# A change to a kernel

A Trainium2 kernel in raw Bass. Each change is traced through the code before it is run; then its result is given, and at the end why.

## The inputs

From the reference program:

~~~python
D_MODEL = 1024
BATCH = 1
SEQ = 256
DEPTH = 2
HEAD_DIM = 64
RET_HEADS = 4
RET_DIM = RET_HEADS * HEAD_DIM
SSD_HEADS = 8
SSD_HEAD_DIM = 64
SSD_INNER = SSD_HEADS * SSD_HEAD_DIM
SSD_GROUPS = 2
SSD_STATE = 64
SSD_CONV = 4
SSD_CONV_DIM = SSD_INNER + 2 * SSD_GROUPS * SSD_STATE
SB_HEADS = 4
SB_DIM = SB_HEADS * HEAD_DIM
D_MIX = RET_DIM + SSD_INNER + SB_DIM
IN_SPLITS = (RET_DIM, RET_DIM, RET_DIM, RET_DIM, SSD_INNER, SSD_CONV_DIM, SSD_HEADS, SB_DIM, SB_DIM, SB_DIM)
D_IN = 4 * RET_DIM + SSD_INNER + SSD_CONV_DIM + SSD_HEADS + 3 * SB_DIM
CHUNK = 128
Q_BLOCK = 128
D_FF = 3584
N_EXPERTS = 8
TOP_K = 2
ROPE_BASE = 10000.0
EPS = 1e-6
N_DENSE = (DEPTH + 1) // 2
N_MOE = DEPTH // 2
kernel_name = 'hybrid_retention_ssd_stickbreaking_moe'
_drawn_inputs = setup_inputs
def setup_inputs(seed: int = 0) -> dict:
    key = jax.random.key(seed)
    ks = jax.random.split(key, 20)
    f32 = jnp.float32
    nrm = lambda k, shape, fan: jax.random.normal(k, shape, f32) * (fan ** -0.5)
    gain = lambda k, shape: 1.0 + 0.02 * jax.random.normal(k, shape, f32)
    dt = jnp.exp(jax.random.uniform(ks[6], (DEPTH, SSD_HEADS), f32) * (math.log(0.1) - math.log(0.001)) + math.log(0.001))
    return {
        'x': jax.random.normal(ks[0], (BATCH, SEQ, D_MODEL), f32),
        'norm1_w': gain(ks[1], (DEPTH, D_MODEL)),
        'w_in': nrm(ks[2], (DEPTH, D_MODEL, D_IN), D_MODEL),
        'ret_norm_w': gain(ks[3], (DEPTH, RET_DIM)),
        'ssd_conv_w': nrm(ks[4], (DEPTH, SSD_CONV, SSD_CONV_DIM), SSD_CONV),
        'ssd_conv_b': 0.01 * jax.random.normal(ks[5], (DEPTH, SSD_CONV_DIM), f32),
        'ssd_dt_bias': dt + jnp.log(-jnp.expm1(-dt)),
        'ssd_a_log': jnp.log(jax.random.uniform(ks[7], (DEPTH, SSD_HEADS), f32, 1.0, 16.0)),
        'ssd_d': gain(ks[8], (DEPTH, SSD_HEADS)),
        'ssd_norm_w': gain(ks[9], (DEPTH, SSD_INNER)),
        'w_out': nrm(ks[10], (DEPTH, D_MIX, D_MODEL), D_MIX),
        'norm2_w': gain(ks[11], (DEPTH, D_MODEL)),
        'ffn_w_gate': nrm(ks[12], (N_DENSE, D_MODEL, D_FF), D_MODEL),
        'ffn_w_up': nrm(ks[13], (N_DENSE, D_MODEL, D_FF), D_MODEL),
        'ffn_w_down': nrm(ks[14], (N_DENSE, D_FF, D_MODEL), D_FF),
        'moe_router': nrm(ks[15], (N_MOE, D_MODEL, N_EXPERTS), D_MODEL),
        'moe_w_gate': nrm(ks[16], (N_MOE, N_EXPERTS, D_MODEL, D_FF), D_MODEL),
        'moe_w_up': nrm(ks[17], (N_MOE, N_EXPERTS, D_MODEL, D_FF), D_MODEL),
        'moe_w_down': nrm(ks[18], (N_MOE, N_EXPERTS, D_FF, D_MODEL), D_FF),
        'final_norm_w': gain(ks[19], (D_MODEL,)),
    }
def setup_inputs(seed=0):
    import zlib
    import numpy as np
    out = dict(_drawn_inputs(seed))
    spreads = {}
    factors = {'ret_norm_w': 3.046, 'ssd_conv_b': 3.13, 'ssd_d': 3.156, 'final_norm_w': 2.837}
    for name, (base, spread) in spreads.items():
        noise = np.random.default_rng([zlib.crc32(name.encode()), seed]).standard_normal(out[name].shape)
        drawn = base * np.exp(spread * noise) if base else spread * noise
        out[name] = jnp.asarray(drawn.astype(out[name].dtype))
    for name, factor in factors.items():
        out[name] = (out[name] * factor).astype(out[name].dtype)
    return out
~~~

## The kernel

This version passes the check below. Parts that the changes do not touch are left out, as marked.

~~~python
from contextlib import ExitStack
import concourse.bass as bass
import numpy as np
from concourse import mybir
F32 = mybir.dt.float32
F32R = mybir.dt.float32r
BF16 = mybir.dt.bfloat16
COMB = [5, 6, 7, 2]
MIXT = [2, 0, 5, 4]
I32 = mybir.dt.int32
ALU = mybir.AluOpType
ACT = mybir.ActivationFunctionType
AX = mybir.AxisListType
P = 128
T = 256
NB = T // P
D = 1024
KD = D // P
LAYERS = 2
HD = 64
RH, SH, BH = 4, 8, 4
SG = 2
TAPS = 4
XT = 6
F = 3584
FC = F // 512
E = 8
EPS = 1e-6
SC = 384
# ... lines 30 to 61 stand in the diff
        if m % HD < HD // 2:
            c[m + HD // 2, C_ROT + m] = -1.0
        else:
            c[m - HD // 2, C_ROT + m] = 1.0
    half = HD // 2
# ... lines 67 to 73 left out
    c[:, C_STRICT:C_STRICT + SC] = np.where(j < i, -1.0, 0.0)
    for h in range(RH):
# ... lines 76 to 86 stand in the diff
                  final_d, const_d, out_d):
    ctx = ExitStack()
    with ctx:
        def sb(name, shape, dt=F32):
            return ctx.enter_context(nc.sbuf_tensor(name, shape, dt))
        def sem(name):
            return ctx.enter_context(nc.semaphore(name))
        raw = sb("raw", [P, RAW, SUB])
        w_hi = sb("w_hi", [P, SPL, SUB], F32R)
        w_lo = sb("w_lo", [P, SPL, SUB], F32R)
        x = sb("x", [P, NB, D])
# ... lines 98 to 103 stand in the diff
        cv = sb("cv", [P, XT, T])
        bqk = sb("bqk", [P, 4, T])
        rv = sb("rv", [P, NB, RH * HD])
        rg = sb("rg", [P, NB, RH * HD])
# ... lines 108 to 115 stand in the diff
        heads8 = sb("heads8", [P, LAYERS, 3, SH])
        small = sb("small", [P, 16, 16])
        rw = sb("rw", [P, KD, E])
        rank_gate = sb("rank_gate", [P, 2, NB, NI])
        cur = sb("cur", [P, 2, NB, 2])
        n_items = sb("n_items", [P, 2], I32)
# ... lines 122 to 130 stand in the diff
        cvf = cv[:].rearrange("p a b -> p (a b)")
# ... lines 132 to 137 stand in the diff
        h2T = flat[:, 0:2048].rearrange("p (k t) -> p k t", k=2 * KD)
        def sm(i, n=16):
# ... lines 140 to 142 left out
        ps = ctx.enter_context(nc.psum_tensor("ps", [P, 8, 512], F32))
        def banks(a, b):
            return ps[:, a:b, :].rearrange("p a n -> p (a n)")
        landed = [sem(f"landed{i}") for i in range(RAW)]
        hi_ready = sem("hi_ready")
        lo_ready = [sem(f"lo_ready{i}") for i in range(RAW)]
        split_used = sem("split_used")
        (x_in, const_in, tables_in, normw0_in, prm_in, normw_in, rw_in, zeros_set, pad_set) = map(
            sem, ("x_in", "const_in", "tables_in", "normw0_in", "prm_in", "normw_in", "rw_in", "zeros_set", "pad_set"))
        (sumsq, rms_ready, rstd_ready, h_ready) = map(sem, ("sumsq", "rms_ready", "rstd_ready", "h_ready"))
        (hT_psum, hT_hi, hT_lo, prm_psum, prm_ready) = map(
            sem, ("hT_psum", "hT_hi", "hT_lo", "prm_psum", "prm_ready"))
# ... lines 155 to 163 left out
        (ret_y, ret_var, ret_std) = map(sem, ("ret_y", "ret_var", "ret_std"))
        (sb_z, sb_ln, sb_sp, sb_log, sb_min, sb_w, sb_wm, sb_y) = map(
            sem, ("sb_z", "sb_ln", "sb_sp", "sb_log", "sb_min", "sb_w", "sb_wm", "sb_y"))
        (mix_ret, mix_ssd, mix_sb, mixT_psum, mixT_hi, mixT_lo, mix_block0, x_mixed) = map(
            sem, ("mix_ret", "mix_ssd", "mix_sb", "mixT_psum", "mixT_hi", "mixT_lo", "mix_block0", "x_mixed"))
        (h2T_psum, h2T_ready, logits, gate_diff, gate_exp, sel_ready, ranks, routed) = map(
            sem, ("h2T_psum", "h2T_ready", "logits", "gate_diff", "gate_exp", "sel_ready", "ranks", "routed"))
        (cur_ready, sel_built, selgT_psum, selgT_ready, gath_psum, gath_hi, gath_lo) = map(
# ... lines 172 to 179 stand in the diff
        def at(pos):
            return pos % 6, pos // 6
        @block.sync
        def _(sp):
            def load(slot, rnd, dst, src):
                if not isinstance(rnd, int) or rnd > 0:
                    sp.wait_ge(lo_ready[slot], rnd)
                sp.dma_start(dst, src).then_inc(landed[slot], 16)
# ... lines 188 to 201 left out
            def item_weights(base_round, wg, wu, wd):
# ... lines 203 to 205 left out
                def gate_up(c, pos, rnd0):
                    for half in range(4):
                        slot, r = at(pos + half)
                        src = (gsrc if half < 2 else usrc)[c, half % 2]
                        load(slot, rnd0 + r, win_view(raw, slot, 512), src)
                def down(c, pos, rnd0):
                    for half in range(2):
                        slot, r = at(pos + half)
                        load(slot, rnd0 + r, raw[:, slot, :].rearrange("p (k n) -> p k n", k=2), dsrc[c, half])
                gate_up(0, 0, base_round)
                with sp.Fori(1, FC) as c:
                    gate_up(c, 4, base_round + (c - 1))
                    down(c - 1, 8, base_round + (c - 1))
# ... lines 219 to 237 stand in the diff
            pool.memset(xbc[:, :, 0:TAPS - 1], 0.0).then_inc(pad_set, 1)
            for l in range(LAYERS):
# ... lines 240 to 260 left out
        def _(act):
            steps = [0]
            def chain(ins):
                steps[0] += 1
                ins.then_inc(act_step, 1)
                act.wait_ge(act_step, steps[0])
# ... lines 267 to 269 left out
            def norm(u, ready, counts):
                nc.scalar.activation(sm(1)[0:1, 4:5], zeros[0:1, 0:1], ACT.Sqrt)
                for b in range(NB):
                    act.wait_ge(ready, counts[b])
                    nc.scalar.activation(hm[:, b, :], x[:, b, :], ACT.Square, accum_out=sm(0)[:, b:b + 1])\
                        .then_inc(sumsq, 1)
                    act.wait_ge(sumsq, 2 * u + b + 1)
                    nc.scalar.activation(sm(1)[:, b:b + 1], sm(0)[:, b:b + 1], ACT.Sqrt, bias=EPS, scale=1.0 / D)\
                        .then_inc(rms_ready, 1)
            def split(g, slot, rnd, n=SUB):
                act.wait_ge(landed[slot], (rnd + 1) * 16)
                if not isinstance(g, int) or g >= SPL:
                    act.wait_ge(split_used, g - (SPL - 1))
                nc.scalar.activation(w_hi[:, slot % SPL, 0:n], raw[:, slot, 0:n], ACT.Copy).then_inc(hi_ready, 1)
            def win_split(l, ci, halves=(0, 1)):
                for half in halves:
                    g = MIX_BASE[l] + 2 * ci + half
                    split(g, g % 6, g // 6, 4 * WIN[ci][2])
# ... lines 288 to 300 stand in the diff
                chunk_done(0)
                act.wait_ge(pad_set, l + 1)
                nc.scalar.activation(xbc[:, 0:4, TAPS - 1:], banks(0, 2).rearrange("p (m t) -> p m t", m=4),
                                     ACT.Copy).then_inc(win_out, 1)
                act.wait_ge(prm_psum, l + 1)
                nc.scalar.activation(prm[:], ps[:, 4, 0:PRM], ACT.Copy).then_inc(prm_ready, 1)
# ... lines 307 to 347 left out
                nc.scalar.activation(rg[:], pv[:, :, 256:512], ACT.Silu).then_inc(win_out, 1)
# ... lines 349 to 351 left out
                nc.scalar.activation(sm(9, 8), sm(9, 8), ACT.Sqrt, bias=EPS, scale=1.0 / HD).then_inc(ret_std, 1)
                chunk_done(6)
                nc.scalar.activation(bv[:].rearrange("p a b -> p (a b)"), ps[:, 0, :], ACT.Copy).then_inc(win_out, 1)
# ... lines 355 to 361 stand in the diff
                nc.scalar.activation(sm(10, 4), sm(10, 4), ACT.Sqrt, bias=EPS, scale=1.0 / 256).then_inc(ssd_rms, 1)
# ... lines 363 to 378 left out
                nc.scalar.activation(hm[:, :, 768:1024], ps[:, 7, :].rearrange("p (b n) -> p b n", b=NB),
                                     ACT.Copy, scale=-1.0).then_inc(mix_sb, 1)
                mixT(2)
                wout_split(l, 3)
# ... lines 383 to 390 stand in the diff
                                         ps[:, 5 + q, :], ACT.Copy).then_inc(gath_hi, 1)
                act.wait_ge(selgT_psum, n + 1)
                nc.scalar.activation(selgT, ps[:, 7, 0:256].rearrange("p (b s) -> p b s", b=NB), ACT.Copy)\
# ... lines 394 to 403 stand in the diff
                        split(g0 + pos, slot, r0 + r)
                    else:
                        split(g0 + pos + (c - 1) * 6, slot, r0 + r + (c - 1))
                def silu():
                    nc.scalar.activation(silu_g, ps[:, 0, :], ACT.Silu).then_inc(silu_done, 1)
                def evac_sT(c):
                    act.wait_ge(sT_psum, it * FC + c + 1)
# ... lines 411 to 417 stand in the diff
                act.wait_ge(split_used, g0 + 2)
                silu()
                sp_(4)
                with act.Fori(1, FC) as c:
# ... lines 422 to 425 left out
                    act.wait_ge(s_ready, it * FC + c)
                    act.wait_ge(split_used, g0 + c * 6)
# ... lines 428 to 430 left out
                    sp_(10, c)
                evac_sT(FC - 1)
# ... lines 433 to 460 stand in the diff
                act.wait_ge(h2T_psum, q + 1)
                nc.scalar.activation(h2T[:, 4 * q:4 * q + 4, :].rearrange("p a b -> p (a b)"), ps[:, q, :], ACT.Copy)\
                    .then_inc(h2T_ready, 1)
            act.wait_ge(gate_diff, 1)
# ... lines 465 to 472 stand in the diff
            V = nc.vector
            def chain(ins):
                steps[0] += 1
                ins.then_inc(dve_step, 1)
                dve.wait_ge(dve_step, steps[0])
            def norm(u):
                if u == 0:
                    dve.wait_ge(normw0_in, 16)
                else:
                    dve.wait_ge(normw_in, 16 * u)
                for b in range(NB):
                    dve.wait_ge(rms_ready, 2 * u + b + 1)
                    V.reciprocal(sm(1)[:, 2 + b:3 + b], sm(1)[:, b:b + 1]).then_inc(rstd_ready, 1)
                    dve.wait_ge(rstd_ready, 2 * u + b + 1)
                    V.scalar_tensor_tensor(hm[:, b, :], x[:, b, :], sm(1)[:, 2 + b:3 + b], normw, ALU.mult, ALU.mult)\
                        .then_inc(h_ready, 1)
            def split(g, slot, n=SUB):
                dve.wait_ge(hi_ready, g + 1)
                V.tensor_tensor(w_lo[:, slot % SPL, 0:n], raw[:, slot, 0:n], w_hi[:, slot % SPL, 0:n].bitcast(F32),
                                ALU.subtract).then_inc(lo_ready[slot], 1)
# ... lines 493 to 496 left out
            def wout_split(l, i):
                g = MIX_BASE[l] + 14 + i
                split(g, g % 6)
# ... lines 500 to 512 stand in the diff
                win_split(l, 2)
# ... lines 514 to 518 left out
                for tap in range(TAPS - 1, -1, -1):
# ... lines 520 to 529 left out
                    if tap == 2:
# ... lines 531 to 537 left out
                        V.scalar_tensor_tensor(sm3(6), sm3(5), -1.0, bc(sm(3, 8).unsqueeze(1), [P, NB, SH]),
                                               ALU.mult, ALU.mult).then_inc(a_ready, 1)
# ... lines 540 to 547 stand in the diff
                dve.wait_ge(rot_psum, l + 1)
                chain(V.tensor_tensor(v4(scr[:, 1, 0:1024]), v4(banks(5, 7)),
                                      bc(cst[:, C_SIN:C_SIN + T].unsqueeze(1), [P, 4, T]), ALU.mult))
                V.tensor_tensor(qkr[:, 0:1024], scr[:, 0, 0:1024], scr[:, 1, 0:1024], ALU.add).then_inc(qk_ready, 1)
# ... lines 552 to 627 left out
                def mixT(q):
                    dve.wait_ge(mixT_hi, 4 * l + q + 1)
                    for k in (2 * q, 2 * q + 1):
                        dst = aT_lo[:, 2 * k:2 * k + 2, :].rearrange("p a b -> p (a b)")
                        hi = aT_hi[:, 2 * k:2 * k + 2, :].rearrange("p a b -> p (a b)").bitcast(F32)
# ... lines 633 to 650 left out
                def add_mixed(b, n):
                    xs = x[:, b, n * 512:(n + 1) * 512]
# ... lines 653 to 661 left out
            def route():
                lg, oh1, oh2, tmp, t2, gts = (sm3(i) for i in (11, 12, 13, 14, 15, 3))
# ... lines 664 to 679 left out
                V.tensor_tensor(lg, oh1, oh2, ALU.add).then_inc(sel_ready, 1)
# ... lines 681 to 686 left out
                for half in range(2):
# ... lines 688 to 695 stand in the diff
                chain(V.tensor_scalar(sm(8, 1), sm(8, 1), float(P), float(E), ALU.is_gt, ALU.mult))
# ... lines 697 to 704 stand in the diff
                dve.wait_ge(cur_ready, n + 1)
                for b in range(NB):
                    V.tensor_scalar(sel[:, b, :], iota, cur[:, 0, b, 1:2], None, ALU.is_equal)
# ... lines 708 to 730 stand in the diff
                    dve.wait_ge(sT_hi, it * FC + c + 1)
                    lo_part(aT_lo[:, 8:12, :], ps[:, 2, :], aT_hi[:, 8:12, :]).then_inc(sT_lo, 1)
                def gate_times_up(c, done):
                    dve.wait_ge(silu_done, it * FC + c + 1)
                    dve.wait_ge(split_used, done)
                    V.tensor_tensor(s_act, ps[:, 1, :], silu_g, ALU.mult).then_inc(s_ready, 1)
# ... lines 737 to 743 stand in the diff
                    lo(6, c)
                    lo(7, c)
                    evac_sT(c - 1)
                    lo(8, c)
# ... lines 748 to 787 stand in the diff
            mm = nc.tensor.matmul
            def passes(out, lhs_hi, lhs_lo, rhs_hi, rhs_lo, start, stop):
                mm(out, lhs_hi, rhs_hi, start=start, stop=False, skip_group_check=True)
                mm(out, lhs_hi, rhs_lo, start=False, stop=False, skip_group_check=True)
                return mm(out, lhs_lo, rhs_hi, start=False, stop=stop, skip_group_check=True)
            def win_chunk(l, ci, halves=(0, 1)):
# ... lines 794 to 798 left out
                for half in halves:
                    g = MIX_BASE[l] + 2 * ci + half
                    pe.wait_ge(lo_ready[g % 6], g // 6 + 1)
                    hi, lo = win_view(w_hi, g % SPL, n), win_view(w_lo, g % SPL, n)
                    first = half == 0
                    for m in range(tiles):
                        out = banks(par, par + 2)[:, m * T:(m + 1) * T]
                        for kk in range(4):
                            k = 4 * half + kk
                            cols = slice(m * P, (m + 1) * P)
# ... lines 809 to 826 left out
                    ins.then_inc(split_used, 1)
# ... lines 828 to 830 left out
            def weighted(dst, s, v, b):
                if b == 0:
# ... lines 833 to 849 stand in the diff
                win_chunk(l, 1)
# ... lines 851 to 931 left out
                def w_out(half, n):
                    g = MIX_BASE[l] + 14 + 2 * half + n
                    pe.wait_ge(lo_ready[g % 6], g // 6 + 1)
                    hi, lo = win_view(w_hi, g % SPL, 512), win_view(w_lo, g % SPL, 512)
# ... lines 936 to 964 left out
                mixT(3)
# ... lines 966 to 975 stand in the diff
                    return slot % SPL
                def proj(bank, pos, c, half):
                    q = wait_sub(pos, c)
                    hi, lo = win_view(w_hi, q, 512), win_view(w_lo, q, 512)
                    for kk in range(4):
                        k = 4 * half + kk
                        ins = passes(ps[:, bank, :], aT_hi[:, k, :], aT_lo[:, k, :], hi[:, kk, :], lo[:, kk, :],
                                     start=k == 0, stop=k == KD - 1)
                    ins.then_inc(split_used, 1)
                def transpose_s(c):
                    pe.wait_ge(s_ready, it * FC + c + 1)
                    for j in range(4):
                        ins = nc.tensor.transpose(ps[:, 2, j * P:(j + 1) * P], s_act[:, j * P:(j + 1) * P], ident)
                    ins.then_inc(sT_psum, 1)
                def down(pos, c, cc):
                    pe.wait_ge(sT_lo, it * FC + cc + 1)
                    for half in range(2):
                        q = wait_sub(pos + half, c)
                        hi = w_hi[:, q, :].rearrange("p (k n) -> p k n", k=2)
                        lo = w_lo[:, q, :].rearrange("p (k n) -> p k n", k=2)
                        for kk in range(2):
                            j = 8 + 2 * half + kk
                            for n in range(2):
                                cols = slice(n * 512, (n + 1) * 512)
# ... lines 1000 to 1008 stand in the diff
                with pe.Fori(1, FC) as c:
                    pe.wait_ge(silu_done, it * FC + c)
# ... lines 1011 to 1013 left out
                    proj(1, 6, c, 0)
# ... lines 1015 to 1025 stand in the diff
                                 sel[:, b, :], start=b == 0, stop=b == NB - 1, skip_group_check=True)
                    if k % 4 == 3:
                        ins.then_inc(gath_psum, 1)
# ... lines 1029 to 1060 stand in the diff
                for j in range(4):
                    k, b = (4 * q + j) // 2, j % 2
# ... lines 1063 to 1069 left out
                             stop=k == KD - 1, skip_group_check=True)
            ins.then_inc(logits, 1)
# ... lines 1072 to 1085 stand in the diff
_OUTS = [((1, T, D), 'float32')]
def kernel(**inputs):
# ... lines 1088 to 1104 left out
~~~

## The check

Each version is built for the chip and then run in the instruction-level simulator with its race detector on. The run must end, and the outputs must be finite and agree with the reference within bounds. A version can fail by a data race, a semaphore race, a deadlock, NaN or inf, wrong values, a read of memory that it has not written, or a refusal by the build. The simulator fills memory that was never written with NaN and refuses most reads of bytes that still belong to an earlier tile.

## Change 1, to the kernel above

~~~diff
--- before.py
+++ after.py
@@ -30,32 +30,27 @@
 RAW, SPL = 6, 3
 SUB = 2048
 MIX_SUBS, ITEM_SUBS = 18, 6 * FC
-DENSE_ITEMS = NB
-FFN_BASE = [MIX_SUBS, 2 * MIX_SUBS + DENSE_ITEMS * ITEM_SUBS]
-MIX_BASE = [0, MIX_SUBS + DENSE_ITEMS * ITEM_SUBS]
-ITEM_BASE = [0, DENSE_ITEMS]
-SEL_BASE = [0, DENSE_ITEMS + 1]
+MIX_BASE = [0, MIX_SUBS + ITEM_SUBS]
+DENSE_BASE, MOE_BASE = MIX_SUBS, 2 * MIX_SUBS + ITEM_SUBS
 WIN = [("xbc", 1536, 512), ("bc_dt", 2048, 264), ("rqk", 0, 512), ("bqk", 2312, 512),
        ("sz", 1024, 512), ("rvg", 512, 512), ("bv", 2824, 256)]
 TILES_T = {"xbc": 4, "bc_dt": 2, "rqk": 4, "bqk": 4}
 PRM = TAPS * XT + XT + 2 + 4
 PRM_B, PRM_N = TAPS * XT, TAPS * XT + XT
-C_ID, C_IOTA, C_LE, C_LT, C_GE, C_ONE, C_ROT = (P * i for i in range(7))
-C_COS, C_SIN = 7 * P, 7 * P + T
+C_ID, C_IOTA, C_LE, C_GE, C_ONE, C_ROT = (P * i for i in range(6))
+C_COS, C_SIN = 6 * P, 6 * P + T
 C_CAUSAL = C_SIN + T
 C_STRICT = C_CAUSAL + SC
 C_RET = C_STRICT + SC
 C_E8 = C_RET + RH * SC
-C_RG = C_E8 + E
+C_ALL = C_E8 + E
 NI = 18
-C_ALL = C_RG + 2 * NB * NI
 def tables():
     c = np.zeros((P, C_ALL), np.float64)
     a = np.arange(P)
     c[:, C_ID:C_ID + P] = np.eye(P)
     c[:, C_IOTA:C_IOTA + P] = a[None, :]
     c[:, C_LE:C_LE + P] = a[:, None] <= a[None, :]
-    c[:, C_LT:C_LT + P] = a[:, None] < a[None, :]
     c[:, C_GE:C_GE + P] = a[:, None] >= a[None, :]
     c[:, C_ONE:C_ONE + P] = 1.0
     for m in range(P):
@@ -76,11 +71,6 @@
         gamma = 1.0 - 2.0 ** (-5.0 - h)
         c[:, C_RET + h * SC:C_RET + (h + 1) * SC] = np.where(j <= i, gamma ** np.maximum(i - j, 0), 0.0) * HD ** -0.5
     c[:, C_E8:C_E8 + E] = np.arange(E) - 100.0
-    rg = np.full((P, 2, NB, NI), -1.0)
-    rg[:, 1] = 1.0
-    for b in range(NB):
-        rg[:, 0, b, b + 1] = a
-    c[:, C_RG:] = rg.reshape(P, 2 * NB * NI)
     return c.astype(np.float32)
 def hybrid_kernel(nc, x_d, norm1_d, w_in_d, ret_norm_d, conv_w_d, conv_b_d, dt_bias_d, a_log_d, d_skip_d,
                   ssd_norm_d, w_out_d, norm2_d, ffn_g_d, ffn_u_d, ffn_d_d, router_d, moe_g_d, moe_u_d, moe_d_d,
@@ -98,6 +88,8 @@
         hm = sb("hm", [P, NB, D])
         aT_hi = sb("aT_hi", [P, 2 * KD, P], F32R)
         aT_lo = sb("aT_lo", [P, 2 * KD, P], F32R)
+        s2T_hi = sb("s2T_hi", [P, NB * 4, P], F32R)
+        s2T_lo = sb("s2T_lo", [P, NB * 4, P], F32R)
         cst = sb("cst", [P, C_ALL])
         qkr = sb("qkr", [P, 4 * SC])
         xbc = sb("xbc", [P, XT, T + TAPS - 1])
@@ -108,8 +100,6 @@
         bv = sb("bv", [P, NB, BH * HD])
         sz = sb("sz", [P, NB, SH * HD])
         xtok = sb("xtok", [P, NB, SH * HD])
-        xdt = sb("xdt", [P, NB, SH * HD])
-        cb = sb("cb", [P, SG, SC])
         scr = sb("scr", [P, 3, 4 * SC])
         prm_rows = sb("prm_rows", [PRM, LAYERS, P])
         prm = sb("prm", [P, PRM])
@@ -122,9 +112,11 @@
         zeros = sb("zeros", [1, P], BF16)
         ident = cst[:, C_ID:C_ID + P]
         iota = cst[:, C_IOTA:C_IOTA + P]
-        m_le, m_lt, m_ge = (cst[:, c:c + P] for c in (C_LE, C_LT, C_GE))
+        m_le, m_ge = (cst[:, c:c + P] for c in (C_LE, C_GE))
         ones = cst[:, C_ONE:C_ONE + P]
         rot = cst[:, C_ROT:C_ROT + P]
+        xdt = hm[:, 1, :].rearrange("p (b n) -> p b n", b=NB)
+        cb = hm[:, 0, 0:SG * SC].rearrange("p (g n) -> p g n", g=SG)
         normw = bqk[:].rearrange("p a b -> p (a b)")
         csT = scr[0:SH, 1, 1024:1024 + T]
         flat = scr[:].rearrange("p a b -> p (a b)")
@@ -132,6 +124,7 @@
         xbf = xbc[:].rearrange("p a b -> p (a b)")[:, 0:4 * SC]
         silu_g, s_act = flat[:, 0:512], flat[:, 512:1024]
         y_sb = flat[:, 1536:2560]
+        silu_g2, s_act2 = flat[:, 0:1024], flat[:, 1024:2048]
         sel = flat[:, 3072:3328].rearrange("p (b s) -> p b s", b=NB)
         selg = flat[:, 3328:3584].rearrange("p (b s) -> p b s", b=NB)
         selgT = flat[:, 3584:3840].rearrange("p (b s) -> p b s", b=NB)
@@ -172,8 +165,8 @@
             sem, ("cur_ready", "sel_built", "selgT_psum", "selgT_ready", "gath_psum", "gath_hi", "gath_lo"))
         (silu_done, s_ready, sT_psum, sT_hi, sT_lo) = map(
             sem, ("silu_done", "s_ready", "sT_psum", "sT_hi", "sT_lo"))
-        (y_zero, y_ready, comb_psum, x_added, stored, dve_step, act_step) = map(
-            sem, ("y_zero", "y_ready", "comb_psum", "x_added", "stored", "dve_step", "act_step"))
+        (y_zero, y_ready, comb_psum, x_added, dense_block0, x_dense, stored, dve_step, act_step) = map(
+            sem, ("y_zero", "y_ready", "comb_psum", "x_added", "dense_block0", "x_dense", "stored", "dve_step", "act_step"))
         block = ctx.enter_context(nc.Block())
         def win_view(buf, slot, n):
             return buf[:, slot, 0:4 * n].rearrange("p (k n) -> p k n", k=4)
@@ -219,19 +212,19 @@
                 down(FC - 1, 6 * FC - 2, base_round)
             sp.wait_ge(x_in, 16)
             mixer_weights(0)
-            with sp.Fori(0, DENSE_ITEMS) as i:
-                item_weights(FFN_BASE[0] // 6 + i * FC, ffn_g_d[0], ffn_u_d[0], ffn_d_d[0])
+            item_weights(DENSE_BASE // 6, ffn_g_d[0], ffn_u_d[0], ffn_d_d[0])
             mixer_weights(1)
             with sp.Fori(0, E) as i:
-                item_weights(FFN_BASE[1] // 6 + i * FC, moe_g_d[0][i], moe_u_d[0][i], moe_d_d[0][i])
+                item_weights(MOE_BASE // 6 + i * FC, moe_g_d[0][i], moe_u_d[0][i], moe_d_d[0][i])
             sp.wait_ge(routed, 1)
             n = sp.value_load(n_items[0:1, 0:1], min_val=E, max_val=2 * E)
             with sp.If(n > E):
                 with sp.Fori(0, E) as i:
-                    item_weights(FFN_BASE[1] // 6 + E * FC + i * FC, moe_g_d[0][i], moe_u_d[0][i], moe_d_d[0][i])
-            sp.wait_ge(h_ready, 2 * 5)
-            sp.dma_start(out_d[0].rearrange("(b p) d -> p b d", p=P), hm[:]).then_inc(stored, 16)
-            sp.wait_ge(stored, 16)
+                    item_weights(MOE_BASE // 6 + E * FC + i * FC, moe_g_d[0][i], moe_u_d[0][i], moe_d_d[0][i])
+            for b in range(NB):
+                sp.wait_ge(h_ready, 2 * 4 + b + 1)
+                sp.dma_start(out_d[0, b * P:(b + 1) * P, :], hm[:, b, :]).then_inc(stored, 16)
+            sp.wait_ge(stored, 16 * NB)
         @block.gpsimd
         def _(pool):
             pool.memset(zeros[:], 0.0).then_inc(zeros_set, 1)
@@ -288,13 +281,15 @@
             def wout_split(l, i):
                 g = MIX_BASE[l] + 14 + i
                 split(g, g % 6, g // 6)
+            def hT(u, bank, q):
+                act.wait_ge(hT_psum, 4 * u + q + 1)
+                nc.scalar.activation(aT_hi[:, 4 * q:4 * q + 4, :].rearrange("p a b -> p (a b)"),
+                                     ps[:, bank + q, :], ACT.Copy).then_inc(hT_hi, 1)
             def mixer(l):
                 def chunk_done(ci):
                     act.wait_ge(split_used, MIX_BASE[l] + 2 * ci + 2)
                 for q in range(4):
-                    act.wait_ge(hT_psum, 4 * l + q + 1)
-                    nc.scalar.activation(aT_hi[:, 4 * q:4 * q + 4, :].rearrange("p a b -> p (a b)"),
-                                         ps[:, 4 + q, :], ACT.Copy).then_inc(hT_hi, 1)
+                    hT(2 * l, 4, q)
                     if l == 0 and q % 2 == 1:
                         win_split(l, 0, (q // 2,))
                 win_split(l, 1)
@@ -355,7 +350,7 @@
                 act.wait_ge(gated, l + 1)
                 for b in range(NB):
                     for g in range(SG):
-                        nc.scalar.activation(xdt[:, b, g * 256:(g + 1) * 256], sz[:, b, g * 256:(g + 1) * 256],
+                        nc.scalar.activation(xtok[:, b, g * 256:(g + 1) * 256], sz[:, b, g * 256:(g + 1) * 256],
                                              ACT.Square, accum_out=sm(10)[:, 2 * b + g:2 * b + g + 1])\
                             .then_inc(gated_sq, 1)
                 act.wait_ge(gated_sq, 4 * (l + 1))
@@ -383,8 +378,8 @@
                 mixT(3)
                 for half in range(2):
                     wout_split(l, 4 + half)
-            def gathered(i, ph):
-                n = i + SEL_BASE[ph]
+            def gathered(i):
+                n = i
                 for q in range(2):
                     act.wait_ge(gath_psum, n * 2 + q + 1)
                     nc.scalar.activation(aT_hi[:, 4 * q:4 * q + 4, :].rearrange("p a b -> p (a b)"),
@@ -394,10 +389,10 @@
                     .then_inc(selgT_ready, 1)
             def take_y():
                 nc.scalar.activation(y_sb, banks(3, 5), ACT.Copy).then_inc(y_ready, 1)
-            def item(i, ph, more=True):
-                it = i + ITEM_BASE[ph]
-                g0 = i * ITEM_SUBS + FFN_BASE[ph]
-                r0 = i * FC + FFN_BASE[ph] // 6
+            def item(i, more=True):
+                it = i + 1
+                g0 = i * ITEM_SUBS + MOE_BASE
+                r0 = i * FC + MOE_BASE // 6
                 def sp_(pos, c=None):
                     slot, r = at(pos)
                     if c is None:
@@ -411,7 +406,7 @@
                     nc.scalar.activation(aT_hi[:, 8:12, :].rearrange("p a b -> p (a b)"), ps[:, 2, :], ACT.Copy)\
                         .then_inc(sT_hi, 1)
                 act.wait_ge(split_used, g0)
-                act.wait_ge(y_zero, i + SEL_BASE[ph] + 1)
+                act.wait_ge(y_zero, i + 1)
                 take_y()
                 sp_(2)
                 sp_(3)
@@ -433,28 +428,55 @@
                 sp_(6 * FC - 1)
                 if more:
                     sp_(6 * FC)
-                gathered(i + 1, ph)
+                gathered(i + 1)
                 if more:
                     sp_(6 * FC + 1)
-            def ffn(ph, last=None):
-                gathered(0, ph)
-                if last is None:
-                    n = DENSE_ITEMS
-                    with act.Fori(0, n) as i:
-                        item(i, ph)
-                else:
-                    n = last + 1
-                    with act.Fori(0, last) as i:
-                        item(i, ph)
-                    item(last, ph, more=False)
-                act.wait_ge(split_used, n * ITEM_SUBS + FFN_BASE[ph])
+            def moe(last):
+                gathered(0)
+                with act.Fori(0, last) as i:
+                    item(i)
+                item(last, more=False)
+                act.wait_ge(split_used, (last + 1) * ITEM_SUBS + MOE_BASE)
                 take_y()
+            def dense():
+                def sp_(pos, c=None):
+                    slot, r = at(pos)
+                    step = 0 if c is None else c - 1
+                    split(DENSE_BASE + pos + step * 6, slot, DENSE_BASE // 6 + r + step)
+                def silu():
+                    nc.scalar.activation(silu_g2, banks(0, 2), ACT.Silu).then_inc(silu_done, 1)
+                def evac_sT(c):
+                    act.wait_ge(sT_psum, c + 1)
+                    act.wait_ge(split_used, DENSE_BASE + 4 + c * 6)
+                    nc.scalar.activation(s2T_hi[:].rearrange("p a b -> p (a b)"), banks(2, 4), ACT.Copy)\
+                        .then_inc(sT_hi, 1)
+                for q in range(4):
+                    hT(1, 0, q)
+                sp_(2)
+                sp_(3)
+                act.wait_ge(split_used, DENSE_BASE + 2)
+                silu()
+                sp_(4)
+                with act.Fori(1, FC) as c:
+                    sp_(5, c)
+                    evac_sT(c - 1)
+                    sp_(6, c)
+                    sp_(7, c)
+                    act.wait_ge(s_ready, c)
+                    act.wait_ge(split_used, c * 6 + DENSE_BASE)
+                    silu()
+                    sp_(8, c)
+                    sp_(9, c)
+                    sp_(10, c)
+                evac_sT(FC - 1)
+                for pos in range(3):
+                    sp_(6 * FC - 1 + pos)
             act.wait_ge(zeros_set, 1)
             norm(0, x_in, (16, 16))
             mixer(0)
             norm(1, x_mixed, (1, 2))
-            ffn(0)
-            norm(2, x_added, [DENSE_ITEMS + 1] * NB)
+            dense()
+            norm(2, x_dense, (1, 2))
             mixer(1)
             norm(3, x_mixed, (3, 4))
             for q in range(4):
@@ -465,8 +487,8 @@
             nc.scalar.activation(sm(6, 2), sm(6, 2), ACT.Exp).then_inc(gate_exp, 1)
             act.wait_ge(routed, 1)
             last = act.value_load(n_items[0:1, 1:2], min_val=E - 1, max_val=2 * E - 1)
-            ffn(1, last)
-            norm(4, x_added, [last + (SEL_BASE[1] + 2)] * NB)
+            moe(last)
+            norm(4, x_added, (last * 2 + 3, last * 2 + 4))
         @block.vector
         def _(dve):
             steps = [0]
@@ -500,13 +522,15 @@
             def lo_part(dst, src, hi):
                 return V.tensor_tensor(dst.rearrange("p a b -> p (a b)"), src,
                                        hi.rearrange("p a b -> p (a b)").bitcast(F32), ALU.subtract)
+            def hT(u, bank, q):
+                dve.wait_ge(hT_hi, 4 * u + q + 1)
+                lo_part(aT_lo[:, 4 * q:4 * q + 4, :], ps[:, bank + q, :], aT_hi[:, 4 * q:4 * q + 4, :])\
+                    .then_inc(hT_lo, 1)
             def bc(ap, shape):
                 return ap.to_broadcast(shape)
             def mixer(l):
                 for q in range(4):
-                    dve.wait_ge(hT_hi, 4 * l + q + 1)
-                    lo_part(aT_lo[:, 4 * q:4 * q + 4, :], ps[:, 4 + q, :], aT_hi[:, 4 * q:4 * q + 4, :])\
-                        .then_inc(hT_lo, 1)
+                    hT(2 * l, 4, q)
                     if l == 0 and q % 2 == 1:
                         win_split(l, 0, (q // 2,))
                 win_split(l, 1)
@@ -540,8 +564,6 @@
                         win_split(l, 3)
                 dve.wait_ge(win_out, 7 * l + 3)
                 dve.wait_ge(tables_in, 16)
-                if l == 0:
-                    V.tensor_copy(rank_gate[:].rearrange("p a b i -> p (a b i)"), cst[:, C_RG:C_ALL])
                 v4 = lambda a: a.rearrange("p (m t) -> p m t", m=4)
                 V.tensor_tensor(v4(scr[:, 0, 0:1024]), v4(scr[:, 2, 0:1024]),
                                 bc(cst[:, C_COS:C_COS + T].unsqueeze(1), [P, 4, T]), ALU.mult)
@@ -688,8 +710,7 @@
                     V.tensor_tensor(rank_gate[:, 1, :, 1 + E * half:1 + E * half + E], gts, tmp, ALU.add)
                 dve.wait_ge(sel_ready, 1)
                 dve.wait_ge(ranks, 1)
-                chain(V.scalar_tensor_tensor(t2, ps[:, 5, 0:16].rearrange("p (b e) -> p b e", b=NB), 1.0, lg,
-                                             ALU.add, ALU.mult))
+                chain(V.tensor_tensor(t2, ps[:, 5, 0:16].rearrange("p (b e) -> p b e", b=NB), lg, ALU.mult))
                 for half in range(2):
                     V.tensor_scalar(rank_gate[:, 0, :, 1 + E * half:1 + E * half + E], t2, -1.0 - P * half, None, ALU.add)
                 chain(V.tensor_reduce(sm(8, 1), ps[:, 5, 16:16 + E], AX.X, ALU.max))
@@ -697,8 +718,8 @@
                 V.tensor_scalar(n_items[:, 0:1], sm(8, 1), float(E), None, ALU.add)
                 V.tensor_scalar(n_items[:, 1:2], sm(8, 1), float(E - 1), None, ALU.add).then_inc(routed, 1)
                 dve.wait_ge(routed, 1)
-            def select(i, ph, dyn):
-                n = i + SEL_BASE[ph]
+            def select(i, dyn):
+                n = i
                 cols = rank_gate[:, :, :, bass.ds(i, 2)] if dyn else rank_gate[:, :, :, i:i + 2]
                 V.tensor_copy(cur[:].rearrange("p a b i -> p (a b) i"), cols.rearrange("p a b i -> p (a b) i"))\
                     .then_inc(cur_ready, 1)
@@ -708,23 +729,23 @@
                     ins = V.tensor_scalar(selg[:, b, :], iota, cur[:, 0, b, 0:1], cur[:, 1, b, 0:1],
                                           ALU.is_equal, ALU.mult)
                 ins.then_inc(sel_built, 1)
-            def gathered(i, ph):
-                n = i + SEL_BASE[ph]
+            def gathered(i):
+                n = i
                 for q in range(2):
                     dve.wait_ge(gath_hi, n * 2 + q + 1)
                     lo_part(aT_lo[:, 4 * q:4 * q + 4, :], ps[:, 5 + q, :], aT_hi[:, 4 * q:4 * q + 4, :])\
                         .then_inc(gath_lo, 1)
-            def add_y(i, ph):
-                n = i + SEL_BASE[ph]
-                dve.wait_ge(comb_psum, n + 1)
+            def add_y(i):
+                n = i
                 for b in range(NB):
+                    dve.wait_ge(comb_psum, n * 2 + b + 1)
                     for h in range(2):
                         xs = x[:, b, h * 512:(h + 1) * 512]
                         ins = V.tensor_tensor(xs, ps[:, COMB[2 * b + h], :], xs, ALU.add)
-                ins.then_inc(x_added, 1)
-            def item(i, ph, more=True):
-                it = i + ITEM_BASE[ph]
-                g0 = i * ITEM_SUBS + FFN_BASE[ph]
+                    ins.then_inc(x_added, 1)
+            def item(i, more=True):
+                it = i + 1
+                g0 = i * ITEM_SUBS + MOE_BASE
                 def lo(pos, c=None):
                     split(g0 + pos if c is None else g0 + pos + (c - 1) * 6, pos % 6)
                 def evac_sT(c):
@@ -737,7 +758,7 @@
                 lo(2)
                 lo(3)
                 lo(4)
-                add_y(i, ph)
+                add_y(i)
                 gate_times_up(0, g0 + 4)
                 with dve.Fori(1, FC) as c:
                     lo(5, c)
@@ -748,40 +769,71 @@
                     lo(9, c)
                     lo(10, c)
                     gate_times_up(c, g0 + 2 + c * 6)
-                dve.wait_ge(x_added, i + (SEL_BASE[ph] + 1))
-                select(i + 1, ph, True)
+                dve.wait_ge(x_added, i * 2 + 2)
+                select(i + 1, True)
                 evac_sT(FC - 1)
                 lo(6 * FC - 1)
                 if more:
                     lo(6 * FC)
-                gathered(i + 1, ph)
+                gathered(i + 1)
                 if more:
                     lo(6 * FC + 1)
-            def ffn(ph, last=None):
-                select(0, ph, False)
-                gathered(0, ph)
-                if last is None:
-                    n = DENSE_ITEMS
-                    with dve.Fori(0, n) as i:
-                        item(i, ph)
-                else:
-                    n = last + 1
-                    with dve.Fori(0, last) as i:
-                        item(i, ph)
-                    item(last, ph, more=False)
-                add_y(n, ph)
-                dve.wait_ge(x_added, n + (SEL_BASE[ph] + 1))
+            def moe(last):
+                select(0, False)
+                gathered(0)
+                with dve.Fori(0, last) as i:
+                    item(i)
+                item(last, more=False)
+                add_y(last + 1)
+                dve.wait_ge(x_added, last * 2 + 4)
+            def dense():
+                def lo(pos, c=None):
+                    split(DENSE_BASE + pos if c is None else DENSE_BASE + pos + (c - 1) * 6, pos % 6)
+                def evac_sT(c):
+                    dve.wait_ge(sT_hi, c + 1)
+                    lo_part(s2T_lo[:], banks(2, 4), s2T_hi[:]).then_inc(sT_lo, 1)
+                def gate_times_up(c, done):
+                    dve.wait_ge(silu_done, c + 1)
+                    dve.wait_ge(split_used, done)
+                    V.tensor_tensor(s_act2, banks(2, 4), silu_g2, ALU.mult).then_inc(s_ready, 1)
+                def add_dense(b):
+                    xs = x[:, b, :]
+                    V.tensor_tensor(xs, banks(4 + 2 * b, 6 + 2 * b), xs, ALU.add).then_inc(x_dense, 1)
+                for q in range(4):
+                    hT(1, 0, q)
+                lo(2)
+                lo(3)
+                gate_times_up(0, DENSE_BASE + 4)
+                lo(4)
+                with dve.Fori(1, FC) as c:
+                    lo(5, c)
+                    evac_sT(c - 1)
+                    lo(6, c)
+                    lo(7, c)
+                    lo(8, c)
+                    lo(9, c)
+                    gate_times_up(c, c * 6 + (DENSE_BASE + 2))
+                    lo(10, c)
+                evac_sT(FC - 1)
+                lo(6 * FC - 1)
+                lo(6 * FC)
+                dve.wait_ge(dense_block0, 1)
+                add_dense(0)
+                dve.wait_ge(split_used, DENSE_BASE + ITEM_SUBS)
+                add_dense(1)
+                lo(6 * FC + 1)
+            V.memset(rank_gate[:], -1.0)
             dve.wait_ge(x_in, 16)
             norm(0)
             mixer(0)
             norm(1)
-            ffn(0)
+            dense()
             norm(2)
             mixer(1)
             norm(3)
             route()
             last = dve.value_load(n_items[0:1, 1:2], min_val=E - 1, max_val=2 * E - 1)
-            ffn(1, last)
+            moe(last)
             norm(4)
         @block.tensor
         def _(pe):
@@ -833,17 +885,19 @@
                     return mm(dst, s[:, 0:P], v[:, 0], start=True, stop=True, skip_group_check=True)
                 mm(dst, s[:, P:T], v[:, 0], start=True, stop=False, skip_group_check=True)
                 return mm(dst, s[:, T:SC], v[:, 1], start=False, stop=True, skip_group_check=True)
-            def mixer(l):
-                opts = dict(skip_group_check=True)
-                pe.wait_ge(h_ready, 2 * (2 * l + 1))
+            def hT(u, bank):
+                pe.wait_ge(h_ready, 2 * u + 2)
                 for q in range(4):
                     for j in range(4):
                         k, b = (4 * q + j) // 2, j % 2
-                        ins = nc.tensor.transpose(ps[:, 4 + q, j * P:(j + 1) * P], hm[:, b, k * P:(k + 1) * P], ident)
+                        ins = nc.tensor.transpose(ps[:, bank + q, j * P:(j + 1) * P], hm[:, b, k * P:(k + 1) * P], ident)
                     ins.then_inc(hT_psum, 1)
-                pe.wait_ge(hT_lo, 4 * l + 2)
+            def mixer(l):
+                opts = dict(skip_group_check=True)
+                hT(2 * l, 4)
+                pe.wait_ge(hT_lo, 8 * l + 2)
                 win_chunk(l, 0, (0,))
-                pe.wait_ge(hT_lo, 4 * l + 4)
+                pe.wait_ge(hT_lo, 8 * l + 4)
                 win_chunk(l, 0, (1,))
                 pe.wait_ge(prm_in, 16 * 7 * LAYERS)
                 nc.tensor.transpose(ps[:, 4, 0:PRM], prm_rows[:, l, :], cst[0:PRM, C_ID:C_ID + PRM]).then_inc(prm_psum, 1)
@@ -966,10 +1020,10 @@
                 pe.wait_ge(mixT_lo, 4 * l + 4)
                 w_out(1, 0)
                 w_out(1, 1)
-            def item(i, ph):
-                it = i + ITEM_BASE[ph]
-                g0 = i * ITEM_SUBS + FFN_BASE[ph]
-                r0 = i * FC + FFN_BASE[ph] // 6
+            def item(i):
+                it = i + 1
+                g0 = i * ITEM_SUBS + MOE_BASE
+                r0 = i * FC + MOE_BASE // 6
                 def wait_sub(pos, c):
                     slot, r = at(pos)
                     pe.wait_ge(lo_ready[slot], r0 + (r + 1) if c is None else r0 + (r + 1) + (c - 1))
@@ -1000,9 +1054,11 @@
                                 ins = passes(ps[:, 3 + n, :], aT_hi[:, j, :], aT_lo[:, j, :], hi[:, kk, cols],
                                              lo[:, kk, cols], start=False, stop=False)
                         ins.then_inc(split_used, 1)
+                pe.wait_ge(gath_lo, i * 2 + 1)
                 proj(0, 0, None, 0)
+                pe.wait_ge(gath_lo, i * 2 + 2)
                 proj(0, 1, None, 1)
-                scatter(i, ph)
+                scatter(i)
                 zero_y()
                 proj(1, 2, None, 0)
                 proj(1, 3, None, 1)
@@ -1015,11 +1071,10 @@
                     proj(1, 7, c, 1)
                     down(8, c, c - 1)
                 transpose_s(FC - 1)
-                gather(i + 1, ph)
+                gather(i + 1)
                 down(6 * FC - 2, None, FC - 1)
-                pe.wait_ge(gath_lo, (i + (SEL_BASE[ph] + 1)) * 2 + 2)
-            def gather(i, ph):
-                pe.wait_ge(sel_built, i + (SEL_BASE[ph] + 1))
+            def gather(i):
+                pe.wait_ge(sel_built, i + 1)
                 for k in range(KD):
                     for b in range(NB):
                         ins = mm(ps[:, 5 + k // 4, (k % 4) * P:(k % 4 + 1) * P], hm[:, b, k * P:(k + 1) * P],
@@ -1029,32 +1084,89 @@
                 for b in range(NB):
                     ins = nc.tensor.transpose(ps[:, 7, b * P:(b + 1) * P], selg[:, b, :], ident)
                 ins.then_inc(selgT_psum, 1)
-            def scatter(i, ph):
-                n = i + (SEL_BASE[ph] + 1)
+            def scatter(i):
+                n = i + 1
                 pe.wait_ge(selgT_ready, n)
                 pe.wait_ge(y_ready, n)
                 for b in range(NB):
                     for h in range(2):
                         ins = mm(ps[:, COMB[2 * b + h], :], selgT[:, b, :], y_sb[:, h * 512:(h + 1) * 512],
                                  start=True, stop=True, skip_group_check=True)
-                ins.then_inc(comb_psum, 1)
+                    ins.then_inc(comb_psum, 1)
+            def zero(at_banks):
+                for bank in at_banks:
+                    ins = mm(ps[:, bank, :], zeros[0:1, 0:P], zeros[0:1, 0:1].to_broadcast([1, 512]), start=True,
+                             stop=False, skip_group_check=True)
+                return ins
             def zero_y():
-                for n in range(2):
-                    ins = mm(ps[:, 3 + n, :], zeros[0:1, 0:P], zeros[0:1, 0:1].to_broadcast([1, 512]), start=True,
-                             stop=False, skip_group_check=True)
-                ins.then_inc(y_zero, 1)
-            def ffn(n, ph):
-                gather(0, ph)
+                zero((3, 4)).then_inc(y_zero, 1)
+            def moe(n):
+                gather(0)
                 zero_y()
-                pe.wait_ge(gath_lo, 2 * SEL_BASE[ph] + 2)
                 with pe.Fori(0, n) as i:
-                    item(i, ph)
-                scatter(n, ph)
+                    item(i)
+                scatter(n)
+            def dense():
+                def wait_sub(pos, c):
+                    slot, r = at(pos)
+                    pe.wait_ge(lo_ready[slot], DENSE_BASE // 6 + r + 1 + (0 if c is None else c - 1))
+                    return slot % SPL
+                def proj(bank, pos, c, half):
+                    q = wait_sub(pos, c)
+                    hi, lo = win_view(w_hi, q, 512), win_view(w_lo, q, 512)
+                    for b in range(NB):
+                        for kk in range(4):
+                            k = 4 * half + kk
+                            ins = passes(ps[:, bank + b, :], aT_hi[:, 2 * k + b, :], aT_lo[:, 2 * k + b, :],
+                                         hi[:, kk, :], lo[:, kk, :], start=k == 0, stop=k == KD - 1)
+                    ins.then_inc(split_used, 1)
+                def transpose_s(c):
+                    pe.wait_ge(s_ready, c + 1)
+                    for b in range(NB):
+                        for j in range(4):
+                            cols = slice(b * 512 + j * P, b * 512 + (j + 1) * P)
+                            ins = nc.tensor.transpose(ps[:, 2 + b, j * P:(j + 1) * P], s_act2[:, cols], ident)
+                    ins.then_inc(sT_psum, 1)
+                def down(pos, c, half, last=False):
+                    q = wait_sub(pos, c)
+                    hi = w_hi[:, q, :].rearrange("p (k n) -> p k n", k=2)
+                    lo = w_lo[:, q, :].rearrange("p (k n) -> p k n", k=2)
+                    for b in range(NB):
+                        for kk in range(2):
+                            j = 4 * b + 2 * half + kk
+                            for n in range(2):
+                                cols = slice(n * 512, (n + 1) * 512)
+                                ins = passes(ps[:, 4 + 2 * b + n, :], s2T_hi[:, j, :], s2T_lo[:, j, :],
+                                             hi[:, kk, cols], lo[:, kk, cols], start=False, stop=False)
+                        if last and b == 0:
+                            ins.then_inc(dense_block0, 1)
+                    ins.then_inc(split_used, 1)
+                hT(1, 0)
+                zero(range(4, 8))
+                pe.wait_ge(hT_lo, 6)
+                proj(0, 0, None, 0)
+                pe.wait_ge(hT_lo, 8)
+                proj(0, 1, None, 1)
+                proj(2, 2, None, 0)
+                proj(2, 3, None, 1)
+                transpose_s(0)
+                with pe.Fori(1, FC) as c:
+                    pe.wait_ge(silu_done, c)
+                    proj(0, 4, c, 0)
+                    proj(0, 5, c, 1)
+                    pe.wait_ge(sT_lo, c)
+                    proj(2, 6, c, 0)
+                    proj(2, 7, c, 1)
+                    down(8, c, 0)
+                    transpose_s(c)
+                    down(9, c, 1)
+                pe.wait_ge(sT_lo, FC)
+                down(6 * FC - 2, None, 0)
+                down(6 * FC - 1, None, 1, last=True)
             pe.wait_ge(const_in, 16)
             pe.wait_ge(zeros_set, 1)
             mixer(0)
-            pe.wait_ge(h_ready, 4)
-            ffn(DENSE_ITEMS, 0)
+            dense()
             mixer(1)
             pe.wait_ge(h_ready, 8)
             for q in range(4):
@@ -1072,14 +1184,14 @@
             pe.wait_ge(sel_ready, 1)
             s3 = sm3(11)
             opts = dict(skip_group_check=True)
-            mm(ps[:, 5, 0:8], m_lt, s3[:, 0], start=True, stop=True, **opts)
+            mm(ps[:, 5, 0:8], m_le, s3[:, 0], start=True, stop=True, **opts)
             mm(ps[:, 5, 8:16], ones, s3[:, 0], start=False, stop=False, **opts)
-            mm(ps[:, 5, 8:16], m_lt, s3[:, 1], start=False, stop=True, **opts)
+            mm(ps[:, 5, 8:16], m_le, s3[:, 1], start=False, stop=True, **opts)
             mm(ps[:, 5, 16:24], ones, s3[:, 0], start=False, stop=False, **opts)
             mm(ps[:, 5, 16:24], ones, s3[:, 1], start=False, stop=True, **opts).then_inc(ranks, 1)
             pe.wait_ge(routed, 1)
             n = pe.value_load(n_items[0:1, 0:1], min_val=E, max_val=2 * E)
-            ffn(n, 1)
+            moe(n)
 _INS = ['x', 'norm1_w', 'w_in', 'ret_norm_w', 'ssd_conv_w', 'ssd_conv_b', 'ssd_dt_bias', 'ssd_a_log', 'ssd_d',
         'ssd_norm_w', 'w_out', 'norm2_w', 'ffn_w_gate', 'ffn_w_up', 'ffn_w_down', 'moe_router', 'moe_w_gate',
         'moe_w_up', 'moe_w_down', 'final_norm_w']
~~~

### Trace

1. Hunks in order.
- Constants: `DENSE_BASE`=18, `MIX_BASE`=[0,60], `MOE_BASE`=78; `C_LT` and `C_RG` dropped.
- Buffers: `s2T_hi/lo` added (8 x 128 each); `xdt`, `cb` become views of `hm`; `silu_g2`, `s_act2` are views of `scr`.
- Semaphores `dense_block0`, `x_dense` added.
- SP: dense weights loaded once; output stored per block.
- ACT, DVE and PE: `hT(u, bank, q)` (on PE `hT(u, bank)`); new `dense()`; `ffn` becomes `moe`; the Square dump goes to `xtok`.
- DVE: `rank_gate` memset to -1; the router ranks lose the added 1.0 (PE's rank matmuls use `m_le`); `add_y` increments `x_added` per block.
- PE: the `gath_lo` wait moves from the end of `item` to its start; `comb_psum` is incremented per block; `zero(at_banks)` added.

2. Weight counts. 18+42=60 and 60+18=78, all multiples of 6, so rounds are 3, 10 and 13. Subs 0 and 1 of the dense item are split by `wout_split(l, 4 + half)`. Subs 42 and 43 at the end of `dense` are g=60 and 61, slots 0 and 1, round 10, the first chunk of mixer 1. ACT and DVE both split 2,3,4, then 5..10 in six trips (up to 40), then 41,42,43. The counts agree.

3. Dense entry. PE `hT(1, 0)` waits `h_ready` 4, which follows `x_mixed`, so the mixer's output has been read from PSUM. Banks 0-3 take the transposes. `hT_lo` is 4 after mixer 0; 6 frees banks 0 and 1 and supplies `aT` 0..7, all that `2 * k + b` with k=0..3 reads. 8 precedes the second half and bank 2. Mixer 1 waits 8+2 and 8+4 with u=2, which fits. `zero(range(4, 8))` opens banks 4-7 with start=True before any start=False `down`.

4. Dense loop: can a bank be overwritten while read? c=1: PE waits `silu_done` 1, then fills banks 0,1; `sT_lo` 1 precedes `proj(2, 6, c, 0)`, so both readers of banks 2,3 are through. `transpose_s(1)` waits `s_ready` 2, set by the DVE product that reads banks 2,3. For c=3, silu waits `split_used` 18+18, gate sub 17 used; the product waits 18+20, up sub 19 used. Last trip: 18+36 and 18+38, correct.
`s2T_hi` reuse: `evac_sT(c-1)` waits 18+4+6(c-1). For c=1 that is 22; for the final `evac_sT(6)` it is 58, meaning sub 39, the previous second `down`, is used. `s_act2` is rewritten only after DVE `evac_sT(c-1)`, which follows the transposes that read it.

5. Could the loop deadlock? DVE puts `gate_times_up` before `lo(10, c)`. The product needs subs through 7, whose lo parts come earlier on DVE, and PE's `down(9, c, 1)` needs `lo(9, c)`, also earlier. ACT `sp_(10, c)` needs sub 7 used. At the end `sp_(43)` needs sub 40 used, which needs `sT_lo` 7 from an earlier DVE step. `add_dense(0)` needs `dense_block0`, inside sub 41, whose lo precedes it. No cycle.

6. Dense exit. `dense_block0` sits on the last b=0 matmul; the Trainium skill (TensorE) states that matmuls complete in program order, so banks 4,5 are final while 6,7 are written. The second add waits `split_used` 60, all 42 subs. Norm 2 waits `x_dense` 1 and 2. The next PE writes to banks 4-7 wait `h_ready` 6. `silu_done`, `s_ready` and the sT semaphores end at 7, and MoE uses `it = i + 1`, so it starts at 7.

7. Router. `m_le` counts the token itself, replacing the added 1.0; unselected tokens give 0, then -1. `rank_gate` column 0 and column 17 hold rank -1 from the memset, which never equals `iota`, so the dummy selections are zero and their gate of -1 does not matter. The tensor_tensor has a single PSUM input.

8. Aliases. After `hT` the h data in `hm` is consumed, so `xdt` and `cb` may use it. Whether the `mix_ret` writes to `hm` fall after the last `cb` and `xdt` reads lies in left-out lines; no finding. `xtok` as Square dump is taken after `gated`; its remaining readers are also left out. Space changes by 8192-4096-3072-800 = +224 bytes per partition, small.

9. MoE counts. Item i: `y_zero` i+1, `y_ready` i+1, `comb_psum` 2i+b+1, `x_added` 2i+2, `sel_built` i+2 for its `gather(i + 1)`. The closing add has index last+1, giving 2·last+4; norm 4 waits 2·last+3 and 2·last+4. SP stores at `h_ready` 9 and 10. All fit.

10. The moved wait. Old `item` ended with a `gath_lo` wait for the gather of i+1. New `item` starts with `pe.wait_ge(gath_lo, i * 2 + 1)` and `i * 2 + 2`. For i=0 and every middle i this precedes `scatter(i)`, which writes banks 5,6,7,2 (`COMB`), so DVE's read of banks 5,6 is closed there.
What of the last trip? With n=8, item 7 ends with `gather(8)` and `down(40)`; no item 8 follows. PE goes to `scatter(n)`, whose waits are `selgT_ready` 9 and `y_ready` 9, and writes banks 5 and 6.

11. Is DVE's last read of banks 5,6 ordered by either wait? The read is `gathered(8)` on DVE: wait `gath_hi`, then `lo_part(..., ps[:, 5 + q, :], ...)` with `.then_inc(gath_lo, 1)`. `selgT_ready` comes from ACT after its own copies of 5,6, covering the ACT reads only; ACT waits there for PE semaphores. `y_ready` comes from `take_y`, after `split_used` reaches 78+8·42=414. That needs PE's `down(41)`, which needs `lo(6 * FC - 1)` on DVE; DVE issues that before `gathered(i + 1)`, not after. `sT_lo` also comes from an earlier DVE step. No wait on `gath_lo` 17 or 18 exists after the loop. So two DVE reads and two PE writes of banks 5 and 6 are unordered. The Trainium skill's PSUM page says the hardware does not arbitrate one bank and quadrant between engines and raises `PSUM_COLLISION`.

12. Does time hide it? After `gather(8)` PE still does two `down` calls, and ACT copies y, so the reads probably finish earlier in a typical run. That is not an order, and a detector that follows semaphores would see none. The conditional second pass (n=16) ends the same way.

13. Weighing. The dense block, its counts and the router trace cleanly; hidden `hm` lifetimes remain unproved. The one fault found is the dropped end-of-loop `gath_lo` wait: PE `scatter(n)` on banks 5,6 against DVE `gathered(last + 1)`. It is missing on every schedule, though overlap is only possible. The forecast is a data race, with some doubt if the detector reports only actual overlaps.

Verdict before the run: it fails with a data race (chance of passing: 24 in 100).

### Result

The version failed with a data race.

~~~text
PsumBankConflict: PSUM bank conflict (core 0): PE WRITE(ps) and the earlier DVE READ(ps) both use PSUM bank 5, partitions 0-31, and nothing orders them: the earlier instruction is DVE instruction #875 and engine PE is only synchronized with DVE instructions through #874.
Prior Instruction I-2036 : DVE TensorTensor wait:S[gath_hi]>=R[DVE_tmp_2033] out=[dt.float32r@aT_lo_set:[[2048, 128], [1, 512]]] in=[dt.float32@ps_set+2560:[[4096, 128], [1, 512]], dt.float32@aT_hi_set:[[2048, 128], [1, 512]]] op=AluOpType.subtract  update:S[gath_lo]++1
Current Instruction I-4372 :  PE Matmult wait:S[y_ready]>=R[PE_tmp_4368] out=[dt.float32@ps_set+2560:[[4096, 128], [1, 512]]] in=[dt.float32@scr_set+1536:[[4608, 128], [1, 512]], dt.float32@scr_set+3584:[[4608, 128], [1, 128]]] start_tensor_calc=True stop_tensor_calc=True tile_size=(128, 128) tile_position=(0, 0) 
~~~

## Trying a fix

Steps 10 and 11 found this. The prior DVE read at `ps_set+2560` is bank 5 in `gathered(last + 1)`; PE's I-4372 is the first matmul of `scatter(n)`, bank `COMB[0]`, waiting only on `y_ready`. The closing scatter needs `gath_lo` at 2n+2 before it.

~~~diff
--- before.py
+++ after.py
@@ -1106,4 +1106,5 @@
                 with pe.Fori(0, n) as i:
                     item(i)
+                pe.wait_ge(gath_lo, n * 2 + 2)
                 scatter(n)
             def dense():
~~~

Gathers 0 to n each add two to `gath_lo`, so 2n+2 is exactly the final count, 18 or 34, and it follows both DVE reads of banks 5 and 6. Those reads need only `gath_hi`, whose gather PE has already issued, so no cycle forms. The waits inside the loop cover every earlier scatter. What remains is a second fault hidden by this stop: the per-block tail, whose counts trace well, is the only part still to run. Chance of passing: 89 in 100.

The patched version passed the check.

The run confirms that the wait closes the gap and that no second fault stood behind it; it was not run on a chip. The patch cures the fault, giving up only the overlap of PE's last scatter with DVE's final gather reads. Restoring the wait at the end of `item` would also serve. The message prints the `y_ready` wait on I-4372 itself; the scatter's `pe.wait_ge(selgT_ready, n)` stands before it too, and neither wait follows the DVE read.

## Why change 1 failed

The deciding rule comes from the PSUM page and from the message: two engines that use one bank and quadrant need an order between them. Before the change, the wait `pe.wait_ge(gath_lo, (i + (SEL_BASE[ph] + 1)) * 2 + 2)` at the end of `item` supplied it for every scatter after item 0's, the one after the loop included; item 0's had `pe.wait_ge(gath_lo, 2 * SEL_BASE[ph] + 2)` before the loop.

On a chip the PSUM page says such overlap is not arbitrated: it raises `PSUM_COLLISION` and mostly corrupts the reader. The last gather's `aT_lo` feeds no projection, and the two halves of one `down` call plus the y copy likely separate the pair, so whether they would overlap is unclear (not run).

The trace in hindsight. Step 11 decided it, and step 10 had named the last trip. One detail of step 12 is loose: after `gather(8)` PE makes a single call, `down(6 * FC - 2, None, FC - 1)`, whose two halves use subs 40 and 41; nothing rests on that count. Step 7's -1 for an unselected token is the first half's value only: with `-1.0 - P * half` the second half gives -129, which never equals `iota` either. The recount holds: 18, 60 and 78 for the bases, 414 for the final `split_used`, 9 for both scatter waits, 224 bytes of growth. Step 8 left the `hm` lifetimes of `xdt` and `cb` and the `xtok` readers to left-out lines; the patched version keeps those aliases and passes, which settles them for the simulator only. Step 12's guess that the reads usually finish first was not tested; step 13's doubt about a detector that reports only actual overlaps is settled, since the message argues from missing order.

To carry over. When a wait moves from the end of a loop body to its start, check what follows the last trip: here the scatter after the loop reuses PSUM banks 5 and 6 that the final gather's DVE reader had not been shown to release.
